# Transformer block with local attention, spectral convolution, gated merge and MLP

A Trainium2 kernel in raw Bass, and a series of changes to it. Each change is traced through the code, then its result is given.

The kernel carries 768 tokens, a group of 512 and a group of 256, through weight tiles of 128 output columns. The sync engine loads each tile into `raw`, the scalar engine copies a high part to `whi`, the vector engine subtracts to get `wlo`, and the tensor engine sums three products per row block in one of two `acc_ps` slots. `acc_ready` tells the readers that a product is complete, and `acc_free` returns the slot; attention, the spectral stages and the norms work mainly in the PSUM tensor `wk`. Modulation columns in `modT` come partly from row dot products on the vector engine, counted by `dot_done` and, for the last sixteen, by `late_done`. The MLP runs in four chunks of an `up` and a `down` pass, and a final norm with scale columns and shift rows is stored from `onat`.

## The inputs

The reference program's inputs, by name, type and shape:

~~~text
x_prompt: float32 [1, 256, 1024]
x_sample: float32 [1, 512, 1024]
c_prompt: float32 [1, 1024]
c_sample: float32 [1, 1024]
w_ada: float32 [1, 1024, 6144]
b_ada: float32 [1, 6144]
norm1_g: float32 [1, 1024]
w_in: float32 [1, 1024, 4352]
attn_sink: float32 [1, 8]
conv_w: float32 [1, 3, 1536]
conv_b: float32 [1, 1536]
filt_w1: float32 [1, 33, 64]
filt_b1: float32 [1, 64]
filt_freq1: float32 [1, 64]
filt_w2: float32 [1, 64, 64]
filt_b2: float32 [1, 64]
filt_freq2: float32 [1, 64]
filt_w3: float32 [1, 64, 2048]
hyena_bias: float32 [1, 2, 512]
w_attn_o: float32 [1, 512, 1024]
w_hyena_o: float32 [1, 512, 1024]
w_out: float32 [1, 1024, 1024]
norm2_g: float32 [1, 1024]
w_up: float32 [1, 1024, 4096]
w_down: float32 [1, 4096, 1024]
w_ada_final: float32 [1024, 2048]
b_ada_final: float32 [2048]
final_g: float32 [1024]
~~~

## The kernel

This version passes the check below. Parts that the changes do not touch are left out, as marked.

~~~python
from contextlib import ExitStack
import concourse.bass as bass
from concourse import mybir
F32 = mybir.dt.float32
F32R = mybir.dt.float32r
ALU = mybir.AluOpType
ACT = mybir.ActivationFunctionType
P = 128
D = 1024
KD = D // P
TS, TP = 512, 256
T = TS + TP
NTB = T // P
GROUPS = ((0, TS), (TS, TP))
HD = 64
NJ = 4
QKV = 768
HY0 = QKV
HW = 512
GATE0 = HY0 + 3 * HW
DFF = 4 * D
NCH = DFF // D
EPS = 1e-6
PI = 3.141592653589793
TWO_PI_A = 6.28125
TWO_PI_B = 0.0019350051879882812
TWO_PI_C = 2 * PI - TWO_PI_A - TWO_PI_B
MAGIC = 12582912.0
T_Q, T_K, T_V, T_HY, T_GATE, T_MERGE, T_OUT, T_MLP = 0, 4, 5, 6, 18, 34, 42, 50
A_MERGE, A_OUT, A_MLP = 34, 50, 58
DOTS = 48
# ... lines 32 to 34 left out
UNITS = ((0, 0, 2), (0, 2, 2), (1, 0, 4))
STEPS = [(u, r) for r in range(2) for u in range(3)]
ATT = [(qb, kv) for qb in range(NTB) for kv in range(2)]
STAGES = {t: [] for t in range(T_MERGE)}
# ... lines 39 to 46 left out
DOTS_AT = {t: [] for t in range(T_MLP)}
# ... lines 48 to 52 left out
DOTS_FRONT, DOTS_OUT = 24, 32
LATE_DOT = [len([n for n in range(DOTS_OUT) if n % 3 == s]) for s in range(2)]
DVE_BLOCKS, POOL_BLOCKS = (0, 1, 3, 4), (2, 5)
def att_keys(qb):
    lo, hi = (0, 4) if qb < 4 else (4, 6)
    first, last = max(qb - 1, lo), min(qb + 1, hi - 1)
    return first, last - first + 1, P * (first - qb + 1)
def program(nc, a, out_p, out_s):
    with ExitStack() as ctx:
        def sem(name):
            return ctx.enter_context(nc.semaphore(name))
        def region(*layouts):
            def size(layout):
                total = 0
                for _, shape, _ in layout:
                    n = 1
                    for d in shape[1:]:
                        n *= d
                    total += n
                return total
            assert max(map(size, layouts)) == size(layouts[-1])
            got = []
            for layout in layouts[:-1]:
                with ExitStack() as e:
                    got.append([e.enter_context(nc.sbuf_tensor(*t)) for t in layout])
            got.append([ctx.enter_context(nc.sbuf_tensor(*t)) for t in layouts[-1]])
            return got
        def sb(name, shape, dt=F32):
            return ctx.enter_context(nc.sbuf_tensor(name, shape, dt))
# ... lines 82 to 124 left out
        NB = [(sqA, accA, tnA, hfA), (sqB, accB, tnB, hfB), (sqB, accB, tnB, hfB)]
# ... lines 126 to 147 left out
        acc_ps = ctx.enter_context(nc.psum_tensor("acc_ps", [P, 2, 1024], F32))
        wk = ctx.enter_context(nc.psum_tensor("wk", [P, 2048], F32))
        c_d = nc.dram_tensor("c_spill", [1, 2 * D], F32).ap()
        gate_d = nc.dram_tensor("gate_spill", [P, 16 * T], F32).ap().rearrange("p (i n) -> p i n", n=T)
        spec_d = [nc.dram_tensor(f"spec{g}", [2, 2, P, (4, 2)[g] * 512], F32).ap() for g in range(2)]
# ... lines 153 to 193 left out
        def uses_to(t):
            if not isinstance(t, int) or t >= T_OUT:
                return t + A_OUT - T_OUT + 1
            return t + 1 if t < T_MERGE else A_MERGE + 2 * (t - T_MERGE) + 2
# ... lines 198 to 211 left out
        def use(kind, n, readers):
            bank_of[kind, n] = len(bank_reader)
            bank_reader.extend(readers)
# ... lines 215 to 230 left out
        def last_reader(u):
            before = [v for v in range(u) if place[v] == place[u]]
            if before:
                return bank_reader[before[-1]]
            return None
        def bank(kind, n, i):
            return 512 * place[bank_of[kind, n] + i]
        def mod_tile_of(i):
            return SC1 + i // 2 if i % 2 == 0 else SH1 + i // 2
        def mod_col(i):
            return 1024 + 512 * (i // 2 % 2) + 2 * (i % 2)
        def flat(t):
            return t[:].rearrange("p k n -> p (k n)")
        def spec_out(e):
            return (fout, fout_b)[e % 4 // 2][:, e % 2]
        def out_rows(b):
            return out_s[0, P * b:P * b + P, :] if b < 4 else out_p[0, P * (b - 4):P * (b - 3), :]
        block = ctx.enter_context(nc.Block())
        @block.sync
        def _(sp):
            def weights(t):
                s = t % 2
                if t >= 2:
                    sp.wait_ge(hi_done, t - 1)
                    sp.wait_ge(lo_done, t - 1)
                sp.dma_start(raw[s][:], w_pre[t]).then_inc(landed[s], 16)
            def mod_load(i):
                if i >= 4:
                    sp.wait_ge(m_used, i - 3)
                sp.dma_start(mraw[:, i % 4], w_adaP[mod_tile_of(i)]).then_inc(ld_mod[i % 4], 16)
            sp.dma_start(vT[:], a["vec"]).then_inc(ld_vec, 16)
            sp.dma_start(zh[0:33, :], a["t_z"]).then_inc(ld_z, 16)
            for i in range(4):
# ... lines 264 to 328 left out
        def _(pool):
# ... lines 330 to 365 left out
            def dot_load(n):
                if n >= 3:
                    pool.wait_ge(dot_done, 2 * (n - 2))
                buf = ring if n < DOTS_FRONT else ring2
                pool.dma_start(buf[:, n % 3], w_adaT[n]).then_inc(ld_dot[n % 3], 16)
            def fold(n):
# ... lines 372 to 385 left out
                for i, op in enumerate((ALU.add, ALU.subtract)):
                    last = pool.tensor_tensor(e4[:, :, i, :], src[:, :, 0:L // 2], back[:, :, 0:L // 2], op)
                last.then_inc(fold_done, 1)
            def unfold(n):
                u, r = STEPS[n]
                g, ct0, nct = UNITS[u]
                L = GROUPS[g][1]
# ... lines 393 to 414 left out
            with pool.Fori(0, KD) as i:
                for s in range(2):
                    pool.wait_ge(dot_done, 2 * DOTS_OUT - 2 + 4 * i + 2 * s)
                    pool.dma_start(ring2[:, s], w_adaT[bass.ds(2 * i + s + DOTS_OUT, 1)].rearrange("o p n -> p (o n)"))\
                        .then_inc(ld_dot[s], 16)
            for i, b in enumerate(POOL_BLOCKS):
                pool.wait_ge(y_normed, i + 1)
                pool.tensor_tensor(onat[:, b], onat[:, b], shrow[:, 1 - b // 4], ALU.add).then_inc(y_pool, 1)
        @block.tensor
        def _(pe):
            def gemm_k(slot, s, k, kw, src, first, last):
                for i, (w, x) in enumerate(((whi[s], 0), (whi[s], 1), (wlo[s], 0))):
                    for c0, L in GROUPS:
                        mm = pe.matmul(acc_ps[:, slot, c0:c0 + L], w[:, kw, :], src[:, x, k, c0:c0 + L],
                                       start=(first and i == 0), stop=(last and i == 2))
                return mm
            def gemm(t, src, parts=None, k_waits=()):
                s = t % 2
                pe.wait_ge(hi_done, t + 1)
                pe.wait_ge(lo_done, t + 1)
                parts = parts or [(t, range(KD))]
                for a_i, ks in parts:
                    if a_i >= 2:
                        pe.wait_ge(acc_free[a_i % 2], a_i // 2)
                    for k in ks:
                        for sm, base in k_waits:
                            pe.wait_ge(sm, base + k)
                        mm = gemm_k(a_i % 2, s, k, k, src, k == ks[0], k == ks[-1])
                    if ks[-1] != KD - 1:
                        mm.then_inc(acc_ready, 1)
                mm.then_inc(acc_ready, 1)
            def gemm_pair():
                for i in range(KD + 2):
                    if i < KD:
                        yield 0, i
                    if i >= 2:
                        yield 1, i - 2
# ... lines 452 to 462 left out
            def spread_c():
                pe.wait_ge(cact_done, 1)
                for g in range(2):
                    for k in range(KD):
                        c = D * g + P * k
                        mm = pe.matmul(wk[:, c:c + P], cact[:, 2 * k + g:2 * k + g + 1].broadcast_to([P, P]), ident[:],
                                       start=True, stop=True)
                mm.then_inc(cb_sig, 1)
            def norm_sum(q):
                pe.wait_ge(n_acc, KD * q + KD)
                o = acc_ps[:, 0, 0:NTB] if q == 2 else wk[:, 0:NTB]
                for b in range(NTB):
                    mm = pe.matmul(o[:, b:b + 1], NB[q][1][:, P * b:P * b + P], ones[:, 0:1], start=True, stop=True)
                mm.then_inc(n_ps, 1)
            def norm_spread(q):
                pe.wait_ge(n_rstd, q + 1)
                for b in range(NTB):
                    mm = pe.matmul(wk[:, P * b:P * b + P], rs[:, b:b + 1].broadcast_to([P, P]), ident[:],
                                   start=True, stop=True)
                mm.then_inc(n_spread, 1)
            def filt_mlp(layer):
                for c0, L in GROUPS:
                    if layer == 0:
                        mm = pe.matmul(acc_ps[0:64, 0, c0:c0 + L], fw1[:], zh[0:33, c0:c0 + L], start=True, stop=True)
                    else:
                        mm = pe.matmul(acc_ps[:, 1, c0:c0 + L], fw2[:], h1[:, c0:c0 + L], start=True, stop=True)
                mm.then_inc(fm_ready, 1)
# ... lines 490 to 540 left out
            def turn_v():
                pe.wait_ge(acc_free[T_V % 2], T_V // 2 + 1)
                pe.wait_ge(rope_step, 5)
                for b in range(NTB):
                    mm = pe.transpose(wk[:, P * b:P * b + P], vtmp[:, P * b:P * b + P], ident[:])
                mm.then_inc(v_turned, 1)
            def take(kind, n, i):
                reader = last_reader(bank_of[kind, n] + i)
                if reader:
                    pe.wait_ge(*reader)
                return bank(kind, n, i)
            def scores(n):
                qb, kv = ATT[n]
                first, nk, _ = att_keys(qb)
                h = slice(HD * kv, HD * kv + HD)
                for j in range(NJ):
                    c = take("scores", n, j)
                    pe.matmul(wk[:, c:c + P * nk], qk[h, j, P * qb:P * qb + P], qk[h, 4, P * first:P * (first + nk)],
                              start=True, stop=True).then_inc(s_ready, 1)
# ... lines 560 to 633 left out
            for t in range(T_MERGE):
# ... lines 635 to 648 left out
                    gemm(t, act)
                if t == 1:
                    rope_turn(0)
                if 1 < t <= T_V:
                    rope_turn(t - 1)
                if t == T_HY:
                    turn_v()
                if t == T_HY + 1:
                    pe.wait_ge(v_rows, 1)
                    pe.wait_ge(rope_done, 5)
                for kind, n in STAGES[t]:
                    run[kind](n)
            def shift_rows(g):
                c = D * (1 - g)
                for k in range(KD):
                    mm = pe.matmul(wk[:, c + P * k:c + P * k + P],
                                   modT[:, SHF + k, g:g + 1].broadcast_to([P, P]), ident[:], start=True, stop=True)
                mm.then_inc(sh_ready, 1)
            for m in range(KD):
# ... lines 668 to 674 left out
            def weights_in(t, s, use):
                pe.wait_ge(hi_done, t + 1)
                pe.wait_ge(lo_done, t + 1)
                pe.wait_ge(acc_free[s], use)
            def up(c, first=0):
                with pe.Fori(first, KD // 2) as i:
                    for s in range(2):
                        weights_in(T_MLP + c * 16 + i * 2 + s, s, A_MLP // 2 + c * 8 + i)
                        for k in range(KD):
                            mm = gemm_k(s, s, k, k, act, k == 0, k == KD - 1)
                        mm.then_inc(acc_ready, 1)
# ... lines 686 to 694 left out
            def down(c):
                with pe.Fori(0, KD // 2) as i:
                    for s in range(2):
                        down_tile(c, i, s)
# ... lines 699 to 703 left out
                mm = gemm_k(s, s, k, k, act, k == 0, k == KD - 1)
                if k == KD - 1:
                    mm.then_inc(acc_ready, 1)
            up(0, first=1)
            down(0)
            with pe.Fori(1, NCH - 1) as c:
                up(c)
                down(c)
            up(NCH - 1)
            pe.wait_ge(late_done, DOTS - DOTS_OUT + 1)
            shift_rows(0)
            shift_rows(1)
            def turn_y(m):
                pe.wait_ge(y_scaled, m + 1)
                if m == 0:
                    pe.wait_ge(sh_copied, 1)
                if m >= 2:
                    pe.wait_ge(y_copied, m - 1)
                for b in range(NTB):
                    c = 1024 * (m % 2) + P * b
                    mm = pe.transpose(wk[:, c:c + P], hfB[:, m % 2, P * b:P * b + P], ident[:])
                mm.then_inc(y_turned, 1)
            for m in range(KD):
                down_tile(NCH - 1, m // 2, m % 2)
                if m >= 1:
                    turn_y(m - 1)
            pe.wait_ge(acc_free[0], A_MLP // 2 + KD * NCH)
            norm_sum(2)
            turn_y(KD - 1)
        @block.scalar
        def _(act_e):
            act_e.dma_start(ident[:], a["t_ident"]).then_inc(ld_ident, 16)
            act_e.dma_start(sink[:], a["attn_sink"].partition_broadcast(P)).then_inc(ld_sink, 16)
            def split_w(t, s=None, count=None):
                s = t % 2 if s is None else s
                act_e.wait_ge(landed[s], landed_at[t] if count is None else count)
                if count is not None or t >= 2:
                    act_e.wait_ge(acc_ready, uses_to(t - 2))
                act_e.activation(whi[s][:], raw[s][:], ACT.Copy).then_inc(hi_done, 1)
            def square(q, k):
                sq, _, tn, _ = NB[q]
                if k >= 2:
                    act_e.wait_ge(n_acc, KD * q + k - 1)
                if q == 0 and k % 2 == 0:
                    act_e.wait_ge(ld_x[k // 2], 16)
                dst = sq[:] if k % 2 == 0 else tn[:, 1]
                act_e.activation(dst, (xT if q else xT0)[:, k, :], ACT.Square).then_inc(n_sq, 1)
            def norm_std(q):
                act_e.wait_ge(n_ps, q + 1)
                o = acc_ps[:, 0, 0:NTB] if q == 2 else wk[:, 0:NTB]
                act_e.activation(rs[:], o, ACT.Sqrt, bias=epsc[:, 0:1], scale=1.0 / D).then_inc(n_std, 1)
            def norm_h(q, k):
                tn, hf = NB[q][2], NB[q][3]
# ... lines 757 to 765 left out
            def norm_hi(q, k):
                act_e.wait_ge(n_hf, 16 * q + 2 * k + 2)
                act_e.activation(act[:, 0, k, :], NB[q][3][:, k % 2, :], ACT.Copy).then_inc(n_hi, 1)
# ... lines 769 to 806 left out
            def expo(n):
                b = n % 2
                nk = att_keys(ATT[n][0])[1]
                act_e.wait_ge(s_sd, n + 1)
                act_e.activation(es[:, b], sd[:, b], ACT.Exp).then_inc(s_es, 1)
                for j in range(NJ):
                    act_e.activation(S[:, b, j, 0:P * nk], S[:, b, j, 0:P * nk], ACT.Exp, bias=nmx[:, b, j:j + 1],
                                     accum_out=den[:, b, j:j + 1]).then_inc(s_exp, 1)
            def turned_out(n):
                nk = att_keys(ATT[n][0])[1]
                for kb in range(nk):
                    c = bank("values", n, kb)
                    act_e.wait_ge(p_ready, p_first[n] + kb + 1)
                    act_e.activation(PT[:, n % 2, kb, :], wk[:, c:c + 512], ACT.Copy).then_inc(p_copied, 1)
            def values_out(n):
                qb, kv = ATT[n]
                h = slice(HD * kv, HD * kv + HD)
                act_e.wait_ge(o_ready, n + 1)
                c = bank("values", n, att_keys(qb)[1])
                act_e.activation(qk[h, 0:NJ, P * qb:P * qb + P], wk[h, c:c + 512].rearrange("p (j n) -> p j n", j=NJ),
                                 ACT.Copy).then_inc(o_copied, 1)
            def turn_out(n):
                for e in range(2):
                    c = bank("turn", n, e)
                    act_e.wait_ge(turn_ready, 2 * n + e + 1)
                    if n >= 1:
                        act_e.wait_ge(fwd_ready, 4 * n)
                    act_e.activation(eoT_hi[:, 512 * e:512 * e + 512], wk[:, c:c + 512], ACT.Copy).then_inc(turn_copied, 1)
                if n == 0:
                    act_e.wait_ge(o_copied, len(ATT))
                    act_e.wait_ge(ld_fwd, 32)
                    act_e.activation(tabF_hi[:], rawF[:], ACT.Copy).then_inc(tab_hi, 1)
                    act_e.activation(tabFp_hi[:], rawFp[:], ACT.Copy).then_inc(tab_hi, 1)
            def inverse_out(n):
                for h in range(2):
                    c = bank("inverse", n, h)
                    act_e.wait_ge(inv_ready, 2 * n + h + 1)
                    if n >= 1:
                        act_e.wait_ge(y_done, n)
                    act_e.activation(yeo[:, 512 * h:512 * h + 512], wk[:, c:c + 512], ACT.Copy).then_inc(inv_copied, 1)
            def split_out(k):
                src = qk[:, k, :] if k < 4 else xv[:, 4 + k, :]
                act_e.activation(act[:, 0, k, :], src, ACT.Copy).then_inc(sp_hi, 1)
            run = {"scores": expo, "turn": turn_out, "inverse": inverse_out,
                   "forward": lambda n: None}
            for t in range(T_MERGE):
                s = t % 2
                act_e.wait_ge(acc_ready, t + 1)
                if t == T_MERGE - 1:
                    act_e.wait_ge(o_copied, len(ATT))
                    for k in range(2):
                        split_out(k)
                src = acc_ps[:, s, 0:T]
                if t < T_V:
                    act_e.activation(qk[:, t, :], src, ACT.Copy).then_inc(acc_free[s], 1)
                elif t == T_V:
                    act_e.activation(vtmp[:], src, ACT.Copy).then_inc(acc_free[s], 1)
                elif t < T_GATE:
                    m = t - T_HY
                    act_e.activation(xv[:, m, :], src, ACT.Identity, bias=vT[:, V_CB + m:V_CB + m + 1],
                                     scale=vT[:, V_CW + 12 + m:V_CW + 13 + m]).then_inc(cv_mid, 1)
                else:
                    i = t - T_GATE
                    if i >= 2:
                        act_e.wait_ge(gate_stored[i % 2], 16 * (i // 2))
                    act_e.activation(gst[:, i % 2, :], src, ACT.Sigmoid).then_inc(acc_free[s], 1)
                if t == T_HY:
                    act_e.wait_ge(v_turned, 1)
                    act_e.activation(V[:].rearrange("p b n -> p (b n)"), wk[:, 0:T], ACT.Copy).then_inc(v_rows, 1)
                if t == T_MERGE - 1:
                    for k in range(2, 4):
                        split_out(k)
                for kind, n in STAGES[t]:
                    if kind == "values":
                        turned_out(n)
                split_w(t + 2)
                if t >= T_GATE:
                    i = t - T_GATE
                    act_e.wait_ge(acc_free[s], t // 2 + 1)
                    act_e.dma_start(gate_d[:, i, :], gst[:, i % 2, :]).then_inc(gate_stored[i % 2], 16)
                for kind, n in STAGES[t]:
                    if kind == "values":
# ... lines 889 to 892 left out
            def gates_back(m):
                act_e.wait_ge(gate_stored[m % 2], 16 * ((KD + m) // 2 + 1))
                for x in range(2):
                    act_e.dma_start(gin[:, m % 2, x, :], gate_d[:, KD * x + m, :]).then_inc(ld_gate[m % 2], 16)
            act_e.wait_ge(z_done, len(STEPS))
            gates_back(0)
# ... lines 899 to 901 left out
            for m in range(KD):
                act_e.wait_ge(mg_done, m + 1)
                act_e.activation(hid[:, 0, m, :], tmp[:, 2, :] if m % 2 else sqB[:], ACT.Copy).then_inc(mg_hi, 1)
                if m + 2 < KD:
                    gates_back(m + 2)
                split_w(T_MERGE + m + 2)
            for m in range(KD):
                act_e.wait_ge(acc_free[m % 2], A_OUT // 2 + m // 2 + 1)
                square(1, m)
                if m < KD - 2:
# ... lines 912 to 916 left out
            act_e.wait_ge(asc_done, KD + 2)
            for k in range(KD):
                norm_h(1, k)
                norm_hi(1, k)
            def up(c):
                with act_e.Fori(0, KD // 2) as i:
                    for s in range(2):
                        u = c * 8 + i * 2 + s
                        act_e.wait_ge(acc_ready, A_MLP + 1 + c * 16 + i * 2 + s)
                        act_e.activation(tmp[:, s, :], acc_ps[:, s, 0:T], ACT.Relu)\
                            .then_inc(acc_free[s], 1)
                        split_w(T_MLP + 2 + c * 16 + i * 2 + s, s, (landed_base + 2 + c * 8 + i) * 16)
                        act_e.wait_ge(up_sq, u + 1)
                        act_e.activation(hid[:, 0, bass.ds(i * 2 + s, 1), :].rearrange("p o n -> p (o n)"),
                                         hfB[:, s, :], ACT.Copy).then_inc(hid_hi, 1)
            with act_e.Fori(0, NCH - 1) as c:
                up(c)
                with act_e.Fori(0, KD // 2) as i:
                    for s in range(2):
                        split_w(T_MLP + KD + 2 + c * 16 + i * 2 + s, s, (landed_base + 6 + c * 8 + i) * 16)
            up(NCH - 1)
            def y_copy(m):
                act_e.wait_ge(y_turned, m + 1)
                c = 1024 * (m % 2)
                act_e.activation(onat[:, :, P * m:P * m + P], wk[:, c:c + T].rearrange("p (b n) -> p b n", b=NTB),
                                 ACT.Copy).then_inc(y_copied, 1)
            act_e.wait_ge(asc_done, KD + 4)
            for m in range(KD):
# ... lines 945 to 947 left out
                if m == 0:
                    act_e.wait_ge(sh_ready, 2)
                    act_e.activation(shrow[:].rearrange("p g n -> p (g n)"), wk[:], ACT.Copy).then_inc(sh_copied, 1)
                    act_e.wait_ge(hid_lo, KD * NCH)
                act_e.wait_ge(acc_free[m % 2], A_OUT // 2 + 1 + KD * NCH + m // 2)
                square(2, m)
                if m >= 2:
                    act_e.wait_ge(y_turned, m - 1)
                for g, (c0, L) in enumerate(GROUPS):
                    last = act_e.activation(hfB[:, m % 2, c0:c0 + L], xT[:, m, c0:c0 + L], ACT.Copy,
                                            scale=asc[:, 2, m, g:g + 1])
                last.then_inc(y_scaled, 1)
                if m >= 1:
                    y_copy(m - 1)
# ... lines 962 to 965 left out
            for b in POOL_BLOCKS:
                act_e.activation(onat[:, b], onat[:, b], ACT.Copy, scale=rs[:, b:b + 1]).then_inc(y_normed, 1)
            for i, b in enumerate(POOL_BLOCKS):
                act_e.wait_ge(y_pool, i + 1)
                act_e.dma_start(out_rows(b), onat[:, b]).then_inc(stored, 16)
        @block.vector
        def _(dve):
            def split_w(t, s=None, count=None):
                s = t % 2 if s is None else s
                dve.wait_ge(landed[s], landed_at[t] if count is None else count)
                dve.wait_ge(hi_done, t + 1)
                dve.tensor_tensor(wlo[s][:], raw[s][:], whi[s][:], ALU.subtract).then_inc(lo_done, 1)
            def norm_acc(q, k):
                sq, acc, tn, _ = NB[q]
                dve.wait_ge(n_sq, KD * q + k + 1)
                if k == 0:
                    dve.tensor_copy(acc[:], sq[:]).then_inc(n_acc, 1)
                else:
                    dve.wait_ge(n_acc, KD * q + k)
                    dve.tensor_tensor(acc[:], acc[:], sq[:] if k % 2 == 0 else tn[:, 1], ALU.add).then_inc(n_acc, 1)
            def norm_rstd(q):
                dve.wait_ge(n_std, q + 1)
                dve.reciprocal(rs[:], rs[:]).then_inc(n_rstd, 1)
            def norm_scale(q):
                for g in range(2):
                    v = (V_N1, V_N2, V_NF)[q]
                    sc = (SC1, SC2, SCF)[q]
                    dve.scalar_tensor_tensor(asc[:, q, :, g], modT[:, sc:sc + KD, g], 1.0, vT[:, v:v + KD],
                                             ALU.add, ALU.mult).then_inc(asc_done, 1)
            def norm_t(q, k):
                if k == 0:
                    dve.wait_ge(n_spread, q + 1)
                if k >= 2 and q:
                    dve.wait_ge(n_hf, 16 * q + 2 * k - 2)
                if q == 0:
                    dve.tensor_tensor(xT0[:, k], xT0[:, k], wk[:, 0:T], ALU.mult).then_inc(n_t, 1)
                    return
                dve.tensor_tensor(NB[q][2][:, k % 2], xT[:, k, :], wk[:, 0:T], ALU.mult).then_inc(n_t, 1)
            def norm_lo(q, k):
                dve.wait_ge(n_hi, KD * q + k + 1)
                dve.tensor_tensor(act[:, 1, k, :], NB[q][3][:, k % 2], act[:, 0, k, :], ALU.subtract).then_inc(n_lo, 1)
            def norm_apply(q, first_t=0, first_lo=0):
                for k in range(first_t, KD + 1):
                    if k < KD:
                        norm_t(q, k)
                    if k >= first_lo + 1:
                        norm_lo(q, k - 1)
            def mod_out(k):
                i = V_BA + SH1 + k
                dve.wait_ge(m_used, 2 * k + 2)
                c = mod_col(2 * k + 1)
                dve.tensor_scalar(modT[:, SH1 + k, :], wk[:, c:c + 2], vT[:, i:i + 1], None, ALU.add)
                c = mod_col(2 * k)
                dve.tensor_scalar(asc[:, 0, k, :], wk[:, c:c + 2], ba1[:, k:k + 1], vT[:, V_N1 + k:V_N1 + k + 1],
                                  ALU.add, ALU.mult).then_inc(asc_done, 1)
            def dot(n):
                rows, cc, junk_o = (ring, cb, junk) if n < DOTS_FRONT else (ring2, cb2, junk2)
                mt = DOT0 + n
                dve.wait_ge(ld_dot[n % 3], 16 * (n // 3 + 1))
                for g in range(2):
                    if n + g:
                        dve.wait_ge(dot_done, 2 * n + g)
                    dve.tensor_tensor_reduce(junk_o[:], rows[:, n % 3], cc[:, g], 1.0, vT[:, V_BA + mt:V_BA + mt + 1],
                                             ALU.mult, ALU.add, modT[:, mt, g:g + 1]).then_inc(dot_done, 1)
            def chain(ins):
                steps[0] += 1
                ins.then_inc(f_step, 1)
                dve.wait_ge(f_step, steps[0])
            steps = [0]
            dve.memset(dacc[:], 0.0).then_inc(late_done, 1)
            dve.wait_ge(ld_vec, 16)
            dve.tensor_scalar(ba1[:], vT[:, V_BA + SC1:V_BA + SC1 + KD], 1.0, None, ALU.add).then_inc(ba1_done, 1)
            dve.wait_ge(csig_done, 1)
            dve.tensor_tensor(cact[:], csig[:], vT[:, V_C:V_C + 16], ALU.mult).then_inc(cact_done, 1)
            dve.wait_ge(ld_filt, 16 * 3)
            for layer in range(2):
                dve.wait_ge(fm_ready, layer + 1)
                h = slice(0, P if layer else 64)
                if layer == 1:
# ... lines 1045 to 1058 left out
            for f, (g, r, kind, p, q) in enumerate(FU):
# ... lines 1060 to 1065 left out
                if kind == 0:
# ... lines 1067 to 1071 left out
                    dve.tensor_tensor(taps[:, p, m0:m0 + 2, :].rearrange("p m n -> p (m n)"),
                                      acc_ps[:, f % 2, :], d[:, 2 * q:2 * q + 2, :].rearrange("p m n -> p (m n)"),
                                      ALU.mult).then_inc(f_free, 1)
                else:
                    dve.wait_ge(f_even, e + 1)
# ... lines 1077 to 1088 left out
                if 12 <= f < 20:
                    norm_t(0, f - 12)
                if f in (taps_over, taps_over + 1):
                    split_w(f - taps_over)
            for k in range(2, KD):
                norm_lo(0, k)
            def conv_sides(t):
                s, m = t % 2, t - T_HY
                dve.wait_ge(cv_mid, m + 1)
                for c0, L in GROUPS:
                    dve.scalar_tensor_tensor(xv[:, m, c0 + 1:c0 + L], acc_ps[:, s, c0:c0 + L - 1], vT[:, V_CW + m:V_CW + m + 1],
                                             xv[:, m, c0 + 1:c0 + L], ALU.mult, ALU.add).then_inc(cv_part, 1)
                for g, (c0, L) in enumerate(GROUPS):
                    dve.wait_ge(cv_part, 2 * m + 1 + g)
                    last = dve.scalar_tensor_tensor(xv[:, m, c0:c0 + L - 1], acc_ps[:, s, c0 + 1:c0 + L],
                                                    vT[:, V_CW + 24 + m:V_CW + 25 + m], xv[:, m, c0:c0 + L - 1], ALU.mult, ALU.add)
                last.then_inc(acc_free[s], 1)
            def rope(j):
                dve.wait_ge(rot_ready, j + 1)
                if j >= 1:
                    dve.wait_ge(rope_done, j)
                dve.tensor_tensor(rt[:], wk[:, 0:T], sin[:], ALU.mult).then_inc(rope_step, 1)
                dve.tensor_tensor(qk[:, j, :], qk[:, j, :], cos[:], ALU.mult).then_inc(rope_mul, 1)
                dve.wait_ge(rope_step, j + 1)
                dve.wait_ge(rope_mul, j + 1)
                dve.tensor_tensor(qk[:, j, :], qk[:, j, :], rt[:], ALU.add).then_inc(rope_done, 1)
            def softmax_in(n):
                qb, kv = ATT[n]
                _, nk, m0 = att_keys(qb)
                b = n % 2
                if n >= 2:
                    dve.wait_ge(p_ready, sum(att_keys(q)[1] for q, _ in ATT[:n - 1]))
                for j in range(NJ):
                    c = bank("scores", n, j)
# ... lines 1123 to 1126 left out
                dve.wait_ge(s_max, NJ * n + NJ)
                dve.tensor_scalar(nmx[:, b], mx[:, b], -1.0, None, ALU.mult).then_inc(s_neg, 1)
                dve.tensor_tensor(sd[:, b], sink[:, NJ * kv:NJ * kv + NJ], mx[:, b], ALU.subtract).then_inc(s_sd, 1)
            def softmax_out(n):
# ... lines 1131 to 1133 left out
                dve.wait_ge(s_es, n + 1)
                dve.tensor_tensor(den[:, b], den[:, b], es[:, b], ALU.add).then_inc(s_den, 1)
                dve.wait_ge(s_den, n + 1)
                dve.reciprocal(rden[:, b], den[:, b]).then_inc(s_rden, 1)
                dve.wait_ge(s_rden, n + 1)
                for j in range(NJ):
                    last = dve.tensor_scalar(S[:, b, j, 0:P * nk], S[:, b, j, 0:P * nk], rden[:, b, j:j + 1], None, ALU.mult)
                last.then_inc(s_norm, 1)
            def products(n):
                dve.wait_ge(ld_spec, 32 * (n + 1))
                dve.wait_ge(tab_lo, 2)
                for b in range(4):
# ... lines 1146 to 1152 left out
                    for pq in range(2):
                        dve.tensor_tensor(cm[:, 512 * pq:512 * pq + 512].rearrange("p (d n) -> p d n", d=2), src,
                                          spec[:, pq, b:b + 1, :].broadcast_to([P, 2, 256]), ALU.mult).then_inc(cross_step, 1)
                    dve.wait_ge(cross_step, 8 * n + 2 * b + 2)
                    dve.tensor_tensor(Y[:, b, 0, :], cm[:, 0:256], cm[:, 768:1024], ALU.add)
# ... lines 1158 to 1168 left out
            def combine(n):
# ... lines 1170 to 1174 left out
                for ct in range(nct):
                    hb = V_HB + 4 * r + ct0 + ct
                    dve.scalar_tensor_tensor(full[:, ct, :], xv[:, 8 + ct0 + ct, c0:c0 + L], vT[:, hb:hb + 1],
                                             full[:, ct, :], ALU.mult, ALU.add).then_inc(y_step, 1)
                    steps_y[0] += 1
                dve.wait_ge(y_step, steps_y[0])
                dve.tensor_tensor(xv[:, 8 + ct0:8 + ct0 + nct, c0:c0 + L], full,
                                  xv[:, 4 * r + ct0:4 * r + ct0 + nct, c0:c0 + L], ALU.mult).then_inc(z_done, 1)
            steps_y = [0]
            def attend(n, t):
                softmax_in(n)
                for d in DOTS_AT[t]:
                    dot(d)
                softmax_out(n)
            def split_out(k):
                src = qk[:, k, :] if k < 4 else xv[:, 4 + k, :]
                dve.wait_ge(sp_hi, k + 1)
                dve.tensor_tensor(act[:, 1, k, :], src, act[:, 0, k, :], ALU.subtract).then_inc(sp_lo, 1)
            run = {"values": lambda n: None, "turn": turn_low, "forward": products,
                   "inverse": combine}
            for t in range(T_MERGE):
                if T_HY <= t < T_GATE:
                    conv_sides(t)
                if t == 1:
                    dve.wait_ge(ld_rope, 16 * 4)
                    dve.wait_ge(ld_sink, 16)
                if t == T_MERGE - 1:
                    for k in range(4):
                        split_out(k)
                split_w(t + 2)
                if 1 <= t <= T_V:
                    rope(t - 1)
                if t == T_GATE:
                    dve.wait_ge(dot_done, 2 * DOTS_FRONT)
                    norm_scale(1)
                if t == 0:
# ... lines 1211 to 1218 left out
                        run[kind](n)
            for k in range(4, KD):
                split_out(k)
            for m in range(KD):
                if m >= 1:
                    dve.wait_ge(mg_done, m)
                dve.wait_ge(ld_gate[m % 2], 32 * (m // 2 + 1))
                for x in range(2):
                    dve.wait_ge(acc_ready, A_MERGE + 2 * m + x + 1)
                    dve.tensor_tensor(tmp[:, x, :], acc_ps[:, x, 0:T], gin[:, m % 2, x, :], ALU.mult)\
                        .then_inc(acc_free[x], 1)
                mg = tmp[:, 2, :] if m % 2 else sqB[:]
                for x in range(2):
                    dve.wait_ge(acc_free[x], A_MERGE // 2 + m + 1)
                dve.tensor_tensor(mg, tmp[:, 0, :], tmp[:, 1, :], ALU.add).then_inc(mg_done, 1)
                split_w(T_MERGE + m + 2)
                dve.wait_ge(mg_hi, m + 1)
                dve.tensor_tensor(hid[:, 1, m, :], mg, hid[:, 0, m, :], ALU.subtract).then_inc(mg_lo, 1)
            def residual(s, m, gate, before):
                if before is not None:
                    dve.wait_ge(acc_free[s], before)
                for g, (c0, L) in enumerate(GROUPS):
                    row = xT[:, bass.ds(m, 1), c0:c0 + L].rearrange("p o n -> p (o n)")
                    last = dve.scalar_tensor_tensor(
                        row, acc_ps[:, s, c0:c0 + L], modT[:, bass.ds(gate + m, 1), g:g + 1].rearrange("p o n -> p (o n)"),
                        row, ALU.mult, ALU.add)
                last.then_inc(acc_free[s], 1)
            dve.wait_ge(ld_x2, 16)
            dve.wait_ge(ld_c2, 16)
            for m in range(KD):
                dve.wait_ge(acc_ready, A_OUT + m + 1)
                residual(m % 2, m, G1, None)
                if m < KD - 2:
                    split_w(T_OUT + m + 2)
# ... lines 1253 to 1265 left out
            def up(c):
                with dve.Fori(0, KD // 2) as i:
                    for s in range(2):
                        u = c * 8 + i * 2 + s
                        dve.wait_ge(acc_free[s], A_MLP // 2 + 1 + c * 8 + i)
                        dve.tensor_tensor(hfB[:, s, :], tmp[:, s, :], tmp[:, s, :], ALU.mult).then_inc(up_sq, 1)
                        split_w(T_MLP + 2 + c * 16 + i * 2 + s, s, (landed_base + 2 + c * 8 + i) * 16)
                        dve.wait_ge(hid_hi, u + 1)
                        m = bass.ds(i * 2 + s, 1)
                        dve.tensor_tensor(hid[:, 1, m, :].rearrange("p o n -> p (o n)"), hfB[:, s, :],
                                          hid[:, 0, m, :].rearrange("p o n -> p (o n)"), ALU.subtract).then_inc(hid_lo, 1)
                        dve.wait_ge(hid_lo, u + 1)
            def down(c, dots=False):
                with dve.Fori(0, KD // 2) as i:
                    for s in range(2):
                        dve.wait_ge(acc_ready, A_MLP + KD + 1 + c * 16 + i * 2 + s)
                        residual(s, i * 2 + s, G2, A_OUT // 2 + 1 + c * 8 + i)
                        split_w(T_MLP + KD + 2 + c * 16 + i * 2 + s, s, (landed_base + 6 + c * 8 + i) * 16)
                        if dots:
                            n = c * KD + i * 2 + s
                            dve.wait_ge(ld_dot[s], 16 * LATE_DOT[s] + 16 + 16 * (c * (KD // 2) + i))
                            dve.wait_ge(late_done, n + 1)
                            for g in range(2):
                                dve.wait_ge(dot_done, 2 * DOTS_OUT + g + 2 * n)
                                dve.tensor_tensor_reduce(junk2[:], ring2[:, s], cb2[:, g], 1.0, 0.0, ALU.mult, ALU.add,
                                                         dacc[:, g:g + 1]).then_inc(dot_done, 1)
                            dve.wait_ge(dot_done, 2 * DOTS_OUT + 2 + 2 * n)
                            dve.tensor_scalar(modT[:, bass.ds(n + DOT0 + DOTS_OUT, 1), :].rearrange("p o g -> p (o g)"),
                                              dacc[:], vT[:, bass.ds(n + V_BA + DOT0 + DOTS_OUT, 1)], None,
                                              ALU.add).then_inc(late_done, 1)
            with dve.Fori(0, 2) as c:
                up(c)
                down(c, dots=True)
            with dve.Fori(2, NCH - 1) as c:
                up(c)
                down(c)
            dve.wait_ge(late_done, DOTS - DOTS_OUT + 1)
            norm_scale(2)
            up(NCH - 1)
            for m in range(KD):
                dve.wait_ge(acc_ready, A_MLP + 16 * (NCH - 1) + KD + m + 1)
                residual(m % 2, m, G2, A_OUT // 2 + 1 + KD * (NCH - 1) + m // 2)
                if m < KD - 2:
                    t = T_MLP + 16 * (NCH - 1) + KD + m + 2
                    split_w(t, m % 2, 16 * (landed_base + (t - T_MLP) // 2 + 1))
                if m >= 1:
# ... lines 1312 to 1316 left out
            for b in DVE_BLOCKS:
                dve.scalar_tensor_tensor(onat[:, b], onat[:, b], rs[:, b:b + 1], shrow[:, 1 - b // 4], ALU.mult,
                                         ALU.add).then_inc(y_dve, 1)
def tables():
    import numpy as np
# ... lines 1322 to 1350 left out
    def rows(m):
        return m.reshape(-1, P, m.shape[1]).transpose(1, 0, 2)
# ... lines 1353 to 1378 left out
_RAW = ["attn_sink", "filt_w1", "filt_b1", "filt_freq1", "filt_w2", "filt_b2", "filt_freq2", "filt_w3"]
def laid_out(inputs):
    import numpy as np
    def tiles(w):
        k, n = w.shape
        return w.reshape(k // P, P, n // P, P).transpose(2, 1, 0, 3)
    def cols(*rows):
        return np.concatenate([np.asarray(r).reshape(-1, P) for r in rows], axis=0).T
# ... lines 1387 to 1404 left out
def kernel(**inputs):
# ... lines 1406 to 1412 left out
    for n, v in host.items():
        arrays["in_" + n] = v
        a[n] = nc.dram_tensor("in_" + n, v.shape, mybir.dt.from_np(v.dtype), kind="ExternalInput").ap()
    out_p = nc.dram_tensor("out_p", (1, TP, D), F32, kind="ExternalOutput").ap()
    out_s = nc.dram_tensor("out_s", (1, TS, D), F32, kind="ExternalOutput").ap()
# ... lines 1418 to 1421 left out
~~~

## The check

Each version is built for the chip and then run in the instruction-level simulator with its race detector on. The run must end, and the outputs must be finite and agree with the reference within bounds. A version can fail by a data race (a PSUM bank conflict among them), a semaphore race, a deadlock, NaN or inf, wrong values, a read of memory that it has not written, or a refusal by the build. The simulator fills memory that was never written with NaN and refuses most reads of bytes that still belong to an earlier tile.

## Change 1, to the kernel above

~~~diff
--- before.py
+++ after.py
@@ -12,6 +12,8 @@
 T = TS + TP
 NTB = T // P
 GROUPS = ((0, TS), (TS, TP))
+HALF = T // 2
+PIECES = ((0, 0, HALF), (0, HALF, TS), (1, TS, T))
 HD = 64
 NJ = 4
 QKV = 768
@@ -239,6 +241,13 @@
             return SC1 + i // 2 if i % 2 == 0 else SH1 + i // 2
         def mod_col(i):
             return 1024 + 512 * (i // 2 % 2) + 2 * (i % 2)
+        def acc(s):
+            return acc_ps[:, s].rearrange("p (h n) -> p h n", n=512)[:, :, 0:HALF]
+        def acc_piece(s, a, b):
+            a, b = (a + 512 - HALF, b + 512 - HALF) if a >= HALF else (a, b)
+            return acc_ps[:, s, a:b]
+        def halves(row):
+            return row.rearrange("p (h n) -> p h n", n=HALF)
         def flat(t):
             return t[:].rearrange("p k n -> p (k n)")
         def spec_out(e):
@@ -424,8 +433,8 @@
         def _(pe):
             def gemm_k(slot, s, k, kw, src, first, last):
                 for i, (w, x) in enumerate(((whi[s], 0), (whi[s], 1), (wlo[s], 0))):
-                    for c0, L in GROUPS:
-                        mm = pe.matmul(acc_ps[:, slot, c0:c0 + L], w[:, kw, :], src[:, x, k, c0:c0 + L],
+                    for h in range(2):
+                        mm = pe.matmul(acc_ps[:, slot, 512 * h:512 * h + HALF], w[:, kw, :], src[:, x, k, HALF * h:HALF * h + HALF],
                                        start=(first and i == 0), stop=(last and i == 2))
                 return mm
             def gemm(t, src, parts=None, k_waits=()):
@@ -856,20 +865,20 @@
                     act_e.wait_ge(o_copied, len(ATT))
                     for k in range(2):
                         split_out(k)
-                src = acc_ps[:, s, 0:T]
+                src = acc(s)
                 if t < T_V:
-                    act_e.activation(qk[:, t, :], src, ACT.Copy).then_inc(acc_free[s], 1)
+                    act_e.activation(halves(qk[:, t, :]), src, ACT.Copy).then_inc(acc_free[s], 1)
                 elif t == T_V:
-                    act_e.activation(vtmp[:], src, ACT.Copy).then_inc(acc_free[s], 1)
+                    act_e.activation(halves(vtmp[:]), src, ACT.Copy).then_inc(acc_free[s], 1)
                 elif t < T_GATE:
                     m = t - T_HY
-                    act_e.activation(xv[:, m, :], src, ACT.Identity, bias=vT[:, V_CB + m:V_CB + m + 1],
+                    act_e.activation(halves(xv[:, m, :]), src, ACT.Identity, bias=vT[:, V_CB + m:V_CB + m + 1],
                                      scale=vT[:, V_CW + 12 + m:V_CW + 13 + m]).then_inc(cv_mid, 1)
                 else:
                     i = t - T_GATE
                     if i >= 2:
                         act_e.wait_ge(gate_stored[i % 2], 16 * (i // 2))
-                    act_e.activation(gst[:, i % 2, :], src, ACT.Sigmoid).then_inc(acc_free[s], 1)
+                    act_e.activation(halves(gst[:, i % 2, :]), src, ACT.Sigmoid).then_inc(acc_free[s], 1)
                 if t == T_HY:
                     act_e.wait_ge(v_turned, 1)
                     act_e.activation(V[:].rearrange("p b n -> p (b n)"), wk[:, 0:T], ACT.Copy).then_inc(v_rows, 1)
@@ -923,7 +932,7 @@
                     for s in range(2):
                         u = c * 8 + i * 2 + s
                         act_e.wait_ge(acc_ready, A_MLP + 1 + c * 16 + i * 2 + s)
-                        act_e.activation(tmp[:, s, :], acc_ps[:, s, 0:T], ACT.Relu)\
+                        act_e.activation(halves(tmp[:, s, :]), acc(s), ACT.Relu)\
                             .then_inc(acc_free[s], 1)
                         split_w(T_MLP + 2 + c * 16 + i * 2 + s, s, (landed_base + 2 + c * 8 + i) * 16)
                         act_e.wait_ge(up_sq, u + 1)
@@ -1095,13 +1104,16 @@
             def conv_sides(t):
                 s, m = t % 2, t - T_HY
                 dve.wait_ge(cv_mid, m + 1)
-                for c0, L in GROUPS:
-                    dve.scalar_tensor_tensor(xv[:, m, c0 + 1:c0 + L], acc_ps[:, s, c0:c0 + L - 1], vT[:, V_CW + m:V_CW + m + 1],
-                                             xv[:, m, c0 + 1:c0 + L], ALU.mult, ALU.add).then_inc(cv_part, 1)
-                for g, (c0, L) in enumerate(GROUPS):
-                    dve.wait_ge(cv_part, 2 * m + 1 + g)
-                    last = dve.scalar_tensor_tensor(xv[:, m, c0:c0 + L - 1], acc_ps[:, s, c0 + 1:c0 + L],
-                                                    vT[:, V_CW + 24 + m:V_CW + 25 + m], xv[:, m, c0:c0 + L - 1], ALU.mult, ALU.add)
+                ends = [sum(group) for group in GROUPS]
+                for i, (_, a, b) in enumerate(PIECES):
+                    b = b - 1 if b in ends else b
+                    dve.scalar_tensor_tensor(xv[:, m, a + 1:b + 1], acc_piece(s, a, b), vT[:, V_CW + m:V_CW + m + 1],
+                                             xv[:, m, a + 1:b + 1], ALU.mult, ALU.add).then_inc(cv_part, 1)
+                for i, (_, a, b) in enumerate(PIECES):
+                    a = a + 1 if a in (0, TS) else a
+                    dve.wait_ge(cv_part, 3 * m + 1 + i)
+                    last = dve.scalar_tensor_tensor(xv[:, m, a - 1:b - 1], acc_piece(s, a, b),
+                                                    vT[:, V_CW + 24 + m:V_CW + 25 + m], xv[:, m, a - 1:b - 1], ALU.mult, ALU.add)
                 last.then_inc(acc_free[s], 1)
             def rope(j):
                 dve.wait_ge(rot_ready, j + 1)
@@ -1225,7 +1237,7 @@
                 dve.wait_ge(ld_gate[m % 2], 32 * (m // 2 + 1))
                 for x in range(2):
                     dve.wait_ge(acc_ready, A_MERGE + 2 * m + x + 1)
-                    dve.tensor_tensor(tmp[:, x, :], acc_ps[:, x, 0:T], gin[:, m % 2, x, :], ALU.mult)\
+                    dve.tensor_tensor(halves(tmp[:, x, :]), acc(x), halves(gin[:, m % 2, x, :]), ALU.mult)\
                         .then_inc(acc_free[x], 1)
                 mg = tmp[:, 2, :] if m % 2 else sqB[:]
                 for x in range(2):
@@ -1237,10 +1249,10 @@
             def residual(s, m, gate, before):
                 if before is not None:
                     dve.wait_ge(acc_free[s], before)
-                for g, (c0, L) in enumerate(GROUPS):
-                    row = xT[:, bass.ds(m, 1), c0:c0 + L].rearrange("p o n -> p (o n)")
+                for g, a, b in PIECES:
+                    row = xT[:, bass.ds(m, 1), a:b].rearrange("p o n -> p (o n)")
                     last = dve.scalar_tensor_tensor(
-                        row, acc_ps[:, s, c0:c0 + L], modT[:, bass.ds(gate + m, 1), g:g + 1].rearrange("p o n -> p (o n)"),
+                        row, acc_piece(s, a, b), modT[:, bass.ds(gate + m, 1), g:g + 1].rearrange("p o n -> p (o n)"),
                         row, ALU.mult, ALU.add)
                 last.then_inc(acc_free[s], 1)
             dve.wait_ge(ld_x2, 16)
~~~

The change writes each product in `acc_ps` as two runs of 384 columns starting at 0 and 512, instead of 512 and 256 columns, and adapts the readers. Two things are to be checked: whether every reader of a `gemm_k` result takes the columns now written, in token order, and whether the pieces and `cv_part` counts in `conv_sides` keep each neighbour term within its group and ordered.

`gemm_k` fills `acc_ps[:, slot, 512 * h:512 * h + HALF]` for h = 0 and 1. Token n lies in column n below 384 and in column n + 128 from 384 on, and each run fits one bank of 512 fp32 values. `acc(s)` views columns 0 to 383 and 512 to 895, and `halves` cuts a 768-token row at 384; the scalar copies, Sigmoid, Relu and merge product pair the two. In `residual`, `acc_piece` gives columns 0:384, 512:640 and 640:896 with `g` 0, 0, 1. Each reader meets the tokens it names.

In `conv_sides` the first loop writes `xv` 1:385, 385:512 and 513:768 from tokens 0:384, 384:511 and 512:767, so tokens 0 and 512 get no left neighbour. The second writes 0:383, 383:511 and 512:767 from 1:384, 384:512 and 513:768, so 511 and 767 get no right one.

Its middle piece overlaps pieces one and two of the first loop and waits for `cv_part` 3m + 2, after both. The outer pieces overlap only their own counterparts, awaited at 3m + 1 and 3m + 3.

Verdict: it passes the check.

Result: the version passed the check.

## Change 2, on top of change 1

~~~diff
--- before.py
+++ after.py
@@ -1237,7 +1237,7 @@
                 dve.wait_ge(ld_gate[m % 2], 32 * (m // 2 + 1))
                 for x in range(2):
                     dve.wait_ge(acc_ready, A_MERGE + 2 * m + x + 1)
-                    dve.tensor_tensor(halves(tmp[:, x, :]), acc(x), halves(gin[:, m % 2, x, :]), ALU.mult)\
+                    dve.tensor_tensor(tmp[:, x, :], acc_ps[:, x, 0:T], gin[:, m % 2, x, :], ALU.mult)\
                         .then_inc(acc_free[x], 1)
                 mg = tmp[:, 2, :] if m % 2 else sqB[:]
                 for x in range(2):
~~~

The change makes the merge product on the vector engine read `acc_ps[:, x, 0:T]` and use flat rows of `tmp` and `gin`. Two things are to be checked: whether columns 0 to `T` of `acc_ps` are those that `gemm_k` writes for the merge tiles, and whether each element of `gin[:, m % 2, x, :]` multiplies the product of the same token.

The wait on `acc_ready` for `A_MERGE + 2 * m + x + 1` makes the product complete, so the question is one of columns. In the version it starts from, `gemm_k` puts tokens 0 to 383 in columns 0 to 383 and tokens 384 to 767 in columns 512 to 895. The range `acc_ps[:, x, 0:T]` ends at column 767. It takes in columns 384 to 511, which this tile's matmuls do not write, and leaves out columns 768 to 895 with tokens 640 to 767.

The Sigmoid writes `gst` through `halves` in token order, `gate_d[:, i, :]` stores that row, and `gin[:, m % 2, x, :]` brings it back, so place n holds the gate of token n. At places 384 to 511 the gate now multiplies old slot contents. At place 512 + j it multiplies the product of token 384 + j.

Both values of `x` are affected alike. `mg` adds the two rows of `tmp`, and `hid` receives the sum place for place. All eight merged rows are wrong from token 384 on, and the output projection and the MLP build on them.

Verdict: it gives wrong values.

Result: the version gave wrong values.

~~~text
output 0 (1, 256, 1024): relative error 1.225e+00 (under 2e-2 is asked for); farthest at (0, 78, 580): -10.708331108093262 for 6.8748979568481445
output 1 (1, 512, 1024): relative error 6.094e-01 (under 2e-2 is asked for); farthest at (0, 499, 681): 11.006219863891602 for -4.3511834144592285
~~~

## Change 3, on top of change 1

~~~diff
--- before.py
+++ after.py
@@ -433,8 +433,8 @@
         def _(pe):
             def gemm_k(slot, s, k, kw, src, first, last):
                 for i, (w, x) in enumerate(((whi[s], 0), (whi[s], 1), (wlo[s], 0))):
-                    for h in range(2):
-                        mm = pe.matmul(acc_ps[:, slot, 512 * h:512 * h + HALF], w[:, kw, :], src[:, x, k, HALF * h:HALF * h + HALF],
+                    for c0, L in GROUPS:
+                        mm = pe.matmul(acc_ps[:, slot, c0:c0 + L], w[:, kw, :], src[:, x, k, c0:c0 + L],
                                        start=(first and i == 0), stop=(last and i == 2))
                 return mm
             def gemm(t, src, parts=None, k_waits=()):
~~~

The change returns the matmuls in `gemm_k` to the `GROUPS` column ranges and leaves the readers of `acc_ps` as they are. Two things are to be checked: whether the columns that `acc` reads are the ones the matmuls write, and whether `acc_piece` maps each token range in `conv_sides` and `residual` to the columns holding those tokens.

With `GROUPS` equal to ((0, 512), (512, 256)), the matmuls write columns 0 to 767 of the slot, with token n in column n. `acc(s)` still views columns 0 to 383 and 512 to 895, and `halves` gives the second run to tokens 384 to 767. Columns 512 to 639 hold tokens 512 to 639 and are delivered as tokens 384 to 511. Columns 640 to 767 are delivered as tokens 512 to 639. Columns 768 to 895 receive nothing from this tile, and whatever an earlier use of the slot left is delivered as tokens 640 to 767. This strikes the `qk` rows, `vtmp`, `xv`, the gates, the merge product and the Relu.

`acc_piece` adds 128 to any range that starts at 384 or later. The piece 384:512 reads columns 512:640, which are tokens 512 to 639, and the piece 512:768 reads 640:896, half of it unwritten by this tile. `conv_sides` and `residual` therefore add the wrong products to every token from 384 on. Only tokens 0 to 383 are read where they were written, and both output groups hold later ones.

Verdict: it gives wrong values.

Result: the version gave wrong values.

~~~text
output 0 (1, 256, 1024): relative error 1.358e+00 (under 2e-2 is asked for); farthest at (0, 214, 477): -1.335127830505371 for 13.087285041809082
output 1 (1, 512, 1024): relative error 7.034e-01 (under 2e-2 is asked for); farthest at (0, 498, 681): 11.039356231689453 for -5.771264553070068
~~~

## Change 4, to the kernel above

~~~diff
--- before.py
+++ after.py
@@ -710,7 +710,7 @@
                 up(c)
                 down(c)
             up(NCH - 1)
-            pe.wait_ge(late_done, DOTS - DOTS_OUT + 1)
+            pe.wait_ge(late_done, DOTS - DOTS_OUT)
             shift_rows(0)
             shift_rows(1)
             def turn_y(m):
@@ -1299,7 +1299,7 @@
             with dve.Fori(2, NCH - 1) as c:
                 up(c)
                 down(c)
-            dve.wait_ge(late_done, DOTS - DOTS_OUT + 1)
+            dve.wait_ge(late_done, DOTS - DOTS_OUT)
             norm_scale(2)
             up(NCH - 1)
             for m in range(KD):
~~~

The change lowers by one the `late_done` count that the tensor engine awaits before `shift_rows` and the vector engine before `norm_scale(2)`. Two things are to be checked: whether every `modT` column that `shift_rows` reads is written before those matmuls start, and whether the `modT` columns that `norm_scale(2)` reads are complete when it runs.

`late_done` gets one increment from `dve.memset(dacc[:], 0.0)` and one from each late dot, n = 0 to 15: 17 in all. A wait for 16 leaves dot 15's `modT` write uncovered by this semaphore. The tensor engine reaches `shift_rows` after `up(NCH - 1)`, whose last tile, t = 50 + 48 + 7 = 105, waits in `weights_in` for `lo_done` 106. The vector engine gives that count with `split_w(105)`, issued in its own `up(NCH - 1)`, long after dot 15. The Trainium skill's PSUM page calls the VectorE queue strict FIFO, and an increment fires on completion, so dot 15's write is done before the matmuls read.

For `norm_scale(2)`, the last late dot stands at c = 1, and the loop `dve.Fori(2, NCH - 1)` follows it. Each step of `up(2)` ends in `dve.wait_ge(hid_lo, u + 1)`, reaching 24 with u = 23. That increment belongs to a vector instruction queued behind dot 15, so passing the wait shows its `modT` write finished. `norm_scale(2)` comes after this wait and reads complete columns.

Verdict: it passes the check.

Result: the version passed the check.

## Change 5, on top of change 1

~~~diff
--- before.py
+++ after.py
@@ -1249,10 +1249,10 @@
             def residual(s, m, gate, before):
                 if before is not None:
                     dve.wait_ge(acc_free[s], before)
-                for g, a, b in PIECES:
-                    row = xT[:, bass.ds(m, 1), a:b].rearrange("p o n -> p (o n)")
+                for g, (c0, L) in enumerate(GROUPS):
+                    row = xT[:, bass.ds(m, 1), c0:c0 + L].rearrange("p o n -> p (o n)")
                     last = dve.scalar_tensor_tensor(
-                        row, acc_piece(s, a, b), modT[:, bass.ds(gate + m, 1), g:g + 1].rearrange("p o n -> p (o n)"),
+                        row, acc_ps[:, s, c0:c0 + L], modT[:, bass.ds(gate + m, 1), g:g + 1].rearrange("p o n -> p (o n)"),
                         row, ALU.mult, ALU.add)
                 last.then_inc(acc_free[s], 1)
             dve.wait_ge(ld_x2, 16)
~~~

The change makes `residual` walk the two `GROUPS` ranges and read `acc_ps[:, s, c0:c0 + L]` instead of walking `PIECES` through `acc_piece`. Two things are to be checked: whether each range read from `acc_ps` holds the products of the tokens in the matching `xT` row, and whether every column read was written by `gemm_k` for that tile.

In the version it starts from, a product's tokens 0 to 383 lie in columns 0 to 383 of the slot and tokens 384 to 767 in columns 512 to 895. `residual` now takes `acc_ps[:, s, 0:512]` for `xT` tokens 0 to 511 and `acc_ps[:, s, 512:768]` for tokens 512 to 767. In the first range only 384 columns match. In the second, column 512 + j holds token 384 + j, so the products of tokens 384 to 639 are scaled by the `g` = 1 gate and added to tokens 512 to 767.

`gemm_k` writes two runs of `HALF` = 384 columns, so columns 384 to 511 belong to no matmul of the tile. What an earlier use of the slot left there is added to `xT` tokens 384 to 511. Columns 768 to 895, with tokens 640 to 767, are read by nobody in `residual`.

The function serves the eight output projection tiles with `G1` and the down tiles of all four chunks with `G2`. Each call spoils `xT` from token 384 on, and the final norm and both outputs are taken from `xT`.

Verdict: it gives wrong values.

Result: the version gave wrong values.

~~~text
output 0 (1, 256, 1024): relative error 1.234e+00 (under 2e-2 is asked for); farthest at (0, 87, 580): 11.955288887023926 for -5.526657581329346
output 1 (1, 512, 1024): relative error 6.751e-01 (under 2e-2 is asked for); farthest at (0, 459, 681): -4.131898880004883 for 10.61274242401123
~~~

## Change 6, on top of change 1

~~~diff
--- before.py
+++ after.py
@@ -878,7 +878,7 @@
                     i = t - T_GATE
                     if i >= 2:
                         act_e.wait_ge(gate_stored[i % 2], 16 * (i // 2))
-                    act_e.activation(halves(gst[:, i % 2, :]), src, ACT.Sigmoid).then_inc(acc_free[s], 1)
+                    act_e.activation(gst[:, i % 2, :], src, ACT.Sigmoid).then_inc(acc_free[s], 1)
                 if t == T_HY:
                     act_e.wait_ge(v_turned, 1)
                     act_e.activation(V[:].rearrange("p b n -> p (b n)"), wk[:, 0:T], ACT.Copy).then_inc(v_rows, 1)
~~~

The change writes the gate Sigmoid to `gst[:, i % 2, :]` as a flat row while its input stays the two-run view `acc(s)`. Two things are to be checked: whether the activation accepts input and output patterns of different rank with equal element counts, and whether the elements land in `gst` in the token order that `gate_d` and `gin` assume.

The input `acc(s)` is a pattern of 2 runs by 384 columns per partition, and the output `gst[:, i % 2, :]` is one run of `T` = 768. The Trainium skill's SBUF page describes an operand as a start address with its own step and count pairs, beside a single channel count for the instruction. Input and output therefore need not be cut alike along the partition. Both cover 128 partitions and 2 × 384 = 768 elements, so the activation has one output place for each input.

The input is walked with the innermost count first: columns 0 to 383, then 512 to 895. `gemm_k` put tokens 0 to 383 and 384 to 767 there, so the k-th element is token k. The flat row receives element k at place k, which is the address that `halves(gst[:, i % 2, :])` names, because that view splits a contiguous row.

The DMA to `gate_d[:, i, :]` copies the row in this order, and the merge reads `halves(gin[:, m % 2, x, :])` with token k at place k. The `gate_stored` wait before the write and the `acc_free` increment after it are untouched.

Verdict: it passes the check.

Result: the version passed the check.
